# A change to a kernel

A Trainium2 kernel in raw Bass. Each change is traced through the code before it is run; then its result is given, and at the end why.

## The inputs

From the reference program:

~~~python
D_MODEL = 1024
BATCH = 1
SEQ = 256
DEPTH = 2
N_A_LAYERS = DEPTH // 2
N_B_LAYERS = DEPTH - N_A_LAYERS
D_FF = 2816
CONV_WIDTH = 3
N_HEADS = 16
N_KV_GROUPS = 4
HEADS_PER_GROUP = N_HEADS // N_KV_GROUPS
HEAD_DIM = D_MODEL // N_HEADS
N_BRANCH = 3
CMP_BLOCK = 32
CMP_STRIDE = 16
CMP_HIDDEN = 2 * HEAD_DIM
SLC_BLOCK = 64
N_SELECT = 16
WINDOW = 512
Q_BLOCK = 128
N_BUCKETS = 32
MAX_EXACT = N_BUCKETS // 2
MAX_DISTANCE = 4096
EPS = 1e-6
NEG = -1e30
BIG = 1e30
QBLK = 128
NORM_EPS = 1e-6
ROPE_BASE = 10000.0
MAX_POS_OFFSET = 4096
A_HEADS = 8
A_HEAD_DIM = 64
IDX_HEADS = 4
IDX_DIM = 64
DSA_TOPK = 256
A_WIDTH = A_HEADS * A_HEAD_DIM
B_HEADS = 4
B_QK_DIM = 64
B_V_DIM = 128
RET_CHUNK = 128
B_WIDTH = B_HEADS * B_V_DIM
C_HEADS = 4
C_QK_DIM = 64
C_V_DIM = 128
C_WIDTH = C_HEADS * C_V_DIM
D_HEADS = 8
D_NOPE_DIM = 64
D_ROPE_DIM = 32
D_V_DIM = 64
D_Q_LORA = 256
D_KV_LORA = 128
D_WIDTH = D_HEADS * D_V_DIM
EVEN_MIX_WIDTH = A_WIDTH + B_WIDTH
EVEN_IN = sum(EVEN_WIDTHS)
def setup_inputs(seed=0):
    out = dict(first_inputs(seed))
    for name, value in second_inputs(seed + 1).items():
        if name != "x":
            out[name + "_2"] = value
    return out
def setup_inputs(seed=0):
    import zlib
    import numpy as np
    out = dict(_drawn_inputs(seed))
    spreads = {}
    factors = {'ffn2_norm': 3.116,
     'attn_q_norm': 7.746,
     'kv_norm': 5.181,
     'k_norm': 7.448,
     'cmp_pe_k': 4.583,
     'post_norm_2': 3.446,
     'diff_subln_2': 6.727,
     'mla_q_norm_2': 8.0,
     'mla_kv_norm_2': 8.0}
    for name, (base, spread) in spreads.items():
        noise = np.random.default_rng([zlib.crc32(name.encode()), seed]).standard_normal(out[name].shape)
        drawn = base * np.exp(spread * noise) if base else spread * noise
        out[name] = __import__('jax').numpy.asarray(drawn.astype(out[name].dtype))
    for name, factor in factors.items():
        out[name] = (out[name] * factor).astype(out[name].dtype)
    return out
~~~

## The kernel

This version passes the check below. Parts that the changes do not touch are left out, as marked.

~~~python
from contextlib import ExitStack
import numpy as np
import concourse.bass as bass
from concourse import mybir
F32 = mybir.dt.float32
F32R = mybir.dt.float32r
BF16 = mybir.dt.bfloat16
I32 = mybir.dt.int32
ALU = mybir.AluOpType
ACT = mybir.ActivationFunctionType
AX = mybir.AxisListType.X
P = 128
T = 256
D = 1024
KT = D // P
FF = 2816
FC = FF // P
# ... lines 18 to 37 left out
def shape_constants():
# ... lines 39 to 58 left out
    base = np.float32(10000.0)
    fb = base ** (-np.arange(32, dtype=np.float32) / np.float32(32))
    fd = base ** (-np.arange(16, dtype=np.float32) / np.float32(16))
    c[:, C_FRB] = fb[i % 32]
    c[64:96, C_FRD] = fd[np.arange(32) % 16]
    c[:, C_PM] = i >= 31
    starts = list(range(17)) + [23, 32, 46, 64, 91, 128, 182, 256]
    e = np.zeros((33, 2, EW), np.float32)
    for m in range(EW):
        rel = 255 - m
        row = 32
        if rel >= 0:
            row = max(b for b in range(24) if starts[b] <= rel)
        e[row, 0, m] = NEG if row == 32 else 1.0
    e[:, 1, :] = e[:, 0, ::-1]
    return c, e.reshape(33, 2 * EW)
def build(nc, a, out):
    ctx = ExitStack()
    with ctx:
        def sb(name, shape, dt=F32):
            return ctx.enter_context(nc.sbuf_tensor(name, shape, dt))
        sems = {}
        def S(name):
            if name not in sems:
                sems[name] = ctx.enter_context(nc.semaphore(name))
            return sems[name]
        raw_a = sb("raw_a", [P, 2, KT, T])
        raw_b = sb("raw_b", [P, 2, D])
# ... lines 87 to 93 stand in the diff
        t384 = sb("t384", [P, 2, 2, 384])
        tcmp = sb("tcmp", [P, 30 * 16])
        onehot = sb("onehot", [33, 2 * EW])
        rb = sb("rb", [33, 16])
        vecs = arena[:, 11].rearrange("p (a b) -> p a b", a=2)
        par = sb("par", [P, 160])
        gains = par[:, 0:88].rearrange("p (g t) -> p g t", t=KT)
        convw = par[:, 88:112].rearrange("p (w t) -> p w t", t=KT)
        gsub, gmq, gmk, gq, gk = par[:, 112:113], par[:, 113:115], par[:, 115:116], par[:, 116:117], par[:, 117:120]
        pe_kv = par[:, 128:160].rearrange("p (v j) -> p v j", v=2)
        w2k = sb("w2k", [P, P])
        w2v = sb("w2v", [P, 64])
        lamp = sb("lamp", [P, 4, 64])
        lam = sb("lam", [P, 4])
        lamj = sb("lamj", [P, 64])
        posi = arena[:, 10].bitcast(I32)
        angles, turn = (arena[:, 8], arena[:, 12]), arena[:, 9]
        rope = sb("rope", [P, 4, T])
        eps = sb("eps", [P, 1])
        lut = sb("lut", [P, 1])
        rt = sb("rt", [P, 512])
        rstd = sb("rstd", [P, 512])
        tmp = sb("tmp", [P, 2, 512])
        gate_hid = sb("gate_hid", [P, 4, T])
# ... lines 118 to 123 stand in the diff
        sm = sb("sm", [P, NP_, 2])
        rs = sb("rs", [P, NP_, 2])
        gates = sb("gates", [P, 2, 48])
        widx = sb("widx", [P, 2, 4])
        hcmp = sb("hcmp", [P, 2, 60])
        kcT = sb("kcT", [P, 60])
        vc = sb("vc", [NC, T])
        top8 = sb("top8", [P, 8])
        bank = [ctx.enter_context(nc.psum_tensor(f"bank{i}", [P, 512], F32)) for i in range(8)]
        fscr = nc.dram_tensor("bias_rows", (P, 16, BW), F32, kind="Internal").ap()
        def acc(o):
            return bank[o // 2][:, (o % 2) * T:(o % 2 + 1) * T]
        ident = cst[:, C_ID:C_ID + P]
        blk1 = cst[:, C_BLK:C_BLK + P]
        one1 = cst[:, C_ONE:C_ONE + P]
        causal = cst[:, C_M:C_M + 384]
        xn = arena[:, 0:8, :].rearrange("p (a b) c -> p a (b c)", a=2)
        raw = arena[:, 0:4]
        raws = arena[:, 4:8]
        kT = arena[:, 8:12]
        kS = arena[:, 12:16]
        vn = arena[:, 16:20].rearrange("p (r t) c -> p r t c", r=2)
        qT = arena[:, 20:28]
        blk = arena[:, 28:36].rearrange("p a c -> p (a c)")[:, 0:1920].rearrange("p (v j c) -> p v j c", v=2, j=16)
        frow = t384[:, :, :, :].rearrange("p a b c -> p (a b c)")
        sqm = arena[:, 36:44]
        eq, ek = arena[:, 0:4], arena[:, 4:8]
        ev = arena[:, 8:12].rearrange("p (t a) c -> p t (a c)", t=2)
        eg = arena[:, 12:16]
        iq, ik = arena[:, 16:18], arena[:, 18]
        bqk = arena[:, 19:23]
# ... lines 155 to 160 left out
        cq, ck = arena[:, 0:4], arena[:, 4:8]
# ... lines 162 to 169 left out
        MIX = {"nsa": [qT[:, i] for i in range(8)],
               "even": [eq[:, i] for i in range(4)] + [bqk[:, i] for i in range(4)],
               "odd": [cq[:, i] for i in range(4)] + [q96[:, 2 * i] for i in range(4)]}
# ... lines 173 to 178 left out
        def conv_advance(ring):
            s = ring.slot()
            ring.base[s] += 32 * KT
            ring.base[1 - s] += 16 * KT
            ring.n += 2 * KT
        class Ring:
            def __init__(self, tag):
# ... lines 186 to 188 left out
                self.base = [0, 0]
            def wait_free(self, eng, i=0, u=0):
                eng.wait_ge(self.free, self.n + u + 1 + 2 * i)
            def wait_loaded(self, eng, i=0, u=0, parts=1):
                s = self.slot(u)
                eng.wait_ge(self.loaded[s], self.base[s] + 16 * parts * (1 + u // 2) + 16 * parts * i)
            def advance(self, chunks=1, parts=1):
                for c in range(chunks):
                    self.base[self.slot(c)] += 16 * parts
# ... lines 198 to 259 left out
        def _(sp):
            wa, wb = Ring("a"), Ring("b")
            def load_ffn(f):
# ... lines 263 to 273 left out
                staged(sp, FC, load_in, load_out)
                wa.advance(FC, 2)
                wb.advance(FC)
# ... lines 277 to 340 left out
        JOBS = {
# ... lines 342 to 344 left out
            "even": [fm(c, bqk[:, 2 * c:2 * c + 2]) for c in range(2)]
# ... lines 346 to 351 left out
            + [fm(6 + c, bg[:, 2 * c:2 * c + 2], ACT.Silu) for c in range(2)]
# ... lines 353 to 355 left out
            + [fm(14 + c, eg[:, 2 * c:2 * c + 2], ACT.Silu) for c in range(2)],
# ... lines 357 to 360 left out
            + [fm(2 + c, cq[:, 2 * c:2 * c + 2]) for c in range(2)]
            + [fm(4 + c, ck[:, 2 * c:2 * c + 2]) for c in range(2)]
            + [nat(6 + c, 0, T, cv[:, :, c * T:(c + 1) * T]) for c in range(2)]
            + [fm(8 + c, cg[:, 2 * c:2 * c + 2], ACT.Silu) for c in range(2)]
            + [fm(10 + c, dg[:, 2 * c:2 * c + 2], ACT.Silu) for c in range(2)],
# ... lines 366 to 401 left out
        def odd_units():
            units = []
            for h in range(4):
                v = [cv[:, t, h * P:(h + 1) * P] for t in range(2)]
                maps = [full(cq[64 * m:64 * m + 64, h], ck[64 * m:64 * m + 64, h], causal, SQRT_D, v, (0, P),
# ... lines 407 to 432 left out
        def _(pe):
            wb = Ring("b")
            n = dict(rn=0, sq=0, sqn=0, pj=0, ffn=0, hid=0, sa=0)
            mm = nc.tensor.matmul
            pe.sem_inc(wb.free, 2)
            def sum_squares(nacc, w, mat, src=None):
                src = sqs[:, :] if src is None else src
# ... lines 440 to 442 left out
                for t in range(nacc):
                    m = mm(bank[6][:, 0:w], mat, src[:, t * w:(t + 1) * w], start=t == 0, stop=t == nacc - 1)
                m.then_inc(S("ss_ready"), 1)
                n["rn"] += 1
            n["hn"] = 0
            def sum_residual():
                pe.wait_ge(S("rt_ready"), n["rn"])
                for j in range(4):
                    n["sqn"] += 1
                    pe.wait_ge(S("sqn_ready"), n["sqn"])
                    for t in (2 * j, 2 * j + 1):
                        m = mm(bank[6][:, 0:T], one1, sqm[:, t, :], start=t == 0, stop=t == KT - 1)
                m.then_inc(S("ss_ready"), 1)
                n["rn"] += 1
            def norm():
                sum_residual()
                n["hn"] += 4
            def wait_hn(k):
                if k % 2 == 0:
                    pe.wait_ge(S("hn_ready"), n["hn"] - 3 + k // 2)
            def mm3(dst, wh, wl, xh, xl, start, stop):
                mm(dst, wh, xh, start=start, stop=False)
                mm(dst, wh, xl, start=False, stop=False)
                return mm(dst, wl, xh, start=False, stop=stop)
            def open_acc():
                for b in range(4):
                    mm(bank[b][:, :], zero[:, 0:P], zero[:, :], start=True, stop=False)
            def add_rows(i, u, xh, xl, chunks):
                last = isinstance(i, int) and 2 * i + u == chunks - 1
                pe.wait_ge(S("b_lo"), wb.n + u + 3 + 2 * i)
                s = wb.slot(u)
                for o in range(KT):
                    c = slice(o * P, (o + 1) * P)
                    m = mm3(acc(o), wbh[:, s, c], wbl[:, s, c], xh, xl, False, False)
                    if o == KT - 1:
                        m.then_inc(wb.free, 1)
                    if last and o % 2:
                        mm(bank[o // 2][:, :], zero[:, 0:P], zero[:, :], start=False, stop=True
                           ).then_inc(S("acc_ready"), 1)
            def ffn():
                open_acc()
# ... lines 484 to 498 stand in the diff
                    add_rows(i, u, hidh[:, hs, :], hidl[:, hs, :], FC)
                staged(pe, FC, up, down)
                for k in ("ffn", "hid", "sa"):
                    n[k] += FC
                wb.advance(FC)
            def conv():
                open_acc()
                def gates_in(i, u):
                    pe.wait_ge(S("conv_ready"), u + 1 + 2 * i)
                    b = 4 + 2 * (u % 2)
                    for g, dst in enumerate((bank[b][:, 0:T], bank[b][:, T:2 * T], bank[b + 1][:, 0:T])):
                        if g != 1:
                            pe.wait_ge(S("a_lo"), n["sa"] + 2 * u + g // 2 + 1 + 4 * i)
                        s, c = (n["sa"] + g // 2) % 2, slice(g % 2 * P, g % 2 * P + P)
                        for k in range(KT):
                            if i is FIRST and u == 0 and g == 0:
                                wait_hn(k)
                            m = mm3(dst, wah[:, s, k, c], wal[:, s, k, c], hnh[:, k, :], hnl[:, k, :],
                                    k == 0, k == KT - 1)
                        if g == 1:
                            m.then_inc(S("bc_ready"), 1)
                    m.then_inc(S("v_ready"), 1)
                def down(i, u):
                    pe.wait_ge(S("conv_ready"), u + 3 + 2 * i)
                    hs = (n["hid"] + u) % 2
                    add_rows(i, u, hidh[:, hs, :], hidl[:, hs, :], KT)
                staged(pe, KT, gates_in, down)
                n["hid"] += KT
                n["sa"] += 2 * KT
                wb.advance(KT)
            def project(name, between=lambda chunk: None):
                jobs = JOBS[name]
                for idx, (chunk, parts, _) in enumerate(jobs):
                    pe.wait_ge(S("a_lo"), n["sa"] + chunk + 1)
                    b = bank[4 + n["pj"] % 2]
                    s = (n["sa"] + chunk) % 2
                    if n["pj"] >= 2:
                        pe.wait_ge(S("pj_evac"), n["pj"] - 1)
                    for part, (kind, at, cols, m_) in enumerate(parts):
                        for k in range(KT):
                            if idx == 0 and part == 0:
                                wait_hn(k)
                            h, l = cols(wah[:, s, k]), cols(wal[:, s, k])
                            if kind == "F":
                                m = mm3(b[0:m_, at:at + T], h, l, hnh[:, k, :], hnl[:, k, :], k == 0, k == KT - 1)
                            else:
                                t = slice(m_ * P, (m_ + 1) * P)
                                m = mm3(b[:, at:at + h.shape[-1]], hnh[:, k, t], hnl[:, k, t], h, l,
# ... lines 547 to 551 left out
                n["sa"] += len(COLS[name])
            def mix_out():
                open_acc()
                for c in range(KT):
                    add_rows(c // 2, c % 2, hnh[:, c, :], hnl[:, c, :], KT)
                wb.advance(KT)
            def attend(name, between=lambda st: None):
                maps = flat(name)
                M, m0_, u0_ = len(maps), MBASE[name], UBASE[name]
                for st in range(M + LAG + 1):
                    between(st)
                    if st < M:
# ... lines 564 to 568 left out
                        if m["kind"] == "full":
                            mm(b[:, 0:T], m["q"][:, P:T], m["k"], start=True, stop=True)
                            mm(b[:, T:384], m["q"][:, 0:P], m["k"][:, 0:P], start=True, stop=True
                               ).then_inc(S("s_ready"), 1)
                        else:
                            mm(b[:, 0:NC], m["q"][:, 0:P], m["k"], start=True, stop=True)
                            mm(b[:, NC:2 * NC], m["q"][:, P:T], m["k"], start=True, stop=True
# ... lines 576 to 593 left out
                    if st >= LAG + 1:
# ... lines 595 to 604 left out
                        if m["kind"] == "full":
                            mm(o[row:row + dv, 0:T], m["v"][0], pt[:, 0:T], start=first, stop=False)
                            x = mm(o[row:row + dv, P:T], m["v"][1], pt[:, T:384], start=False, stop=last)
                        else:
                            x = mm(o[row:row + dv, 0:T], m["v"], pt[0:NC, 0:T], start=first, stop=last)
# ... lines 610 to 624 left out
                         ).then_inc(S("par_turned"), 1)
            norm()
            ffn()
            norm()
            conv()
            norm()
            ffn()
            norm()
            def kv_between(c):
                if c == 2:
                    pe.wait_ge(S("onehot_loaded"), 32)
                    pe.wait_ge(S("rb_one"), 1)
                    mm(bank[0][0:16, 0:EW], rb[:, :], onehot[:, 0:EW], start=True, stop=True)
                    for i in range(2):
                        for b in range(NC):
                            at = EW + 224 + P * i - 16 * b
                            x = mm(bank[1][:, (i * NC + b) * 16:(i * NC + b + 1) * 16], onehot[:, at:at + P], rb[:, :],
                                   start=True, stop=True)
                    x.then_inc(S("bias_ready"), 1)
                elif c in (3, 5):
                    sum_squares(1, 512, blk1)
            project("kv", kv_between)
            pe.wait_ge(S("cmp_w_loaded"), 32)
            for v in range(2):
                pe.wait_ge(S("blk_ready"), 8 * (v + 1))
                if v == 1:
                    pe.wait_ge(S("rt_ready"), n["rn"])
                for j in range(16):
# ... lines 653 to 660 stand in the diff
                    mm(bank[0][:, 0:60], w2k[:, :], hcmp[:, 0, :], start=True, stop=True)
                    for g in range(4):
                        x = mm(bank[1][0:NC, g * 64:(g + 1) * 64], hcmp[:, 1, g * NC:(g + 1) * NC], w2v[:, :],
                               start=True, stop=True)
                    x.then_inc(S("kc_ready"), 1)
                else:
                    sum_squares(1, 60 if c == 1 else 512, blk1)
            project("q", q_between)
            sum_squares(1, 512, blk1)
            pe.wait_ge(S("nsa_in"), 1)
            pe.wait_ge(S("swap_kT"), 32)
            attend("nsa")
            pe.wait_ge(S("mix_ready"), 1)
            mix_out()
            norm()
            ffn()
            norm()
            def index_scores(heads):
                for h in heads:
                    r = slice(64 * (h % 2), 64 * (h % 2) + 64)
                    if h >= 2:
                        pe.wait_ge(S("relu_ready"), h - 1)
                    for tt in range(2):
                        x = mm(bank[h % 2][:, tt * T:(tt + 1) * T], iq[r, h // 2, tt * P:(tt + 1) * P], ik[r, :],
                               start=True, stop=True)
                    x.then_inc(S("idx_ready"), 1)
            def retention_scores(heads):
                for h in heads:
# ... lines 689 to 693 left out
                    mm(b[:, 0:T], k[:, 0:P], q, start=True, stop=True)
                    mm(b[:, T:384], k[:, P:T], q[:, P:T], start=True, stop=True).then_inc(S("ret_s"), 1)
            def retention_values(heads):
                for h in heads:
# ... lines 698 to 702 left out
                    mm(o[:, 0:T], bv[:, 0, h * P:(h + 1) * P], p[:, 0:T], start=True, stop=False)
                    mm(o[:, P:T], bv[:, 1, h * P:(h + 1) * P], p[:, T:384], start=False, stop=True
                       ).then_inc(S("ret_o"), 1)
            def even_between(c):
                if c == 2:
                    pe.wait_ge(S("pj_evac"), PJ["q"] + 2)
                    for j in range(2):
                        x = mm(bank[2 + j][:, :], cst[:, C_PB:C_PB + P],
                               bqk[:, 2 * j:2 * j + 2, :], start=True, stop=True)
# ... lines 712 to 727 left out
                elif c == 10:
                    pe.wait_ge(S("ret_out"), 4)
                    for j in range(2):
                        x = mm(bank[2 + j][:, :], one1, bqk[:, 2 * j:2 * j + 2, :], start=True, stop=True)
# ... lines 732 to 742 left out
            def odd_between(c):
# ... lines 744 to 747 left out
                elif c == 4:
                    pe.wait_ge(S("pj_evac"), PJ["even"] + 3)
                    mm(bank[7][64:96, 0:T], cst[64:96, C_PD + 64:C_PD + 96], dkr[64:96, :], start=True, stop=True
                       ).then_inc(S("dkr_swap"), 1)
                elif c == 5:
                    pe.wait_ge(S("latent_w_loaded"), 32)
                    pe.wait_ge(S("lat_ready"), 1)
                    for h in range(8):
                        for k in range(2):
                            x = mm(bank[h // 2][0:96, h % 2 * T:(h % 2 + 1) * T], uq[:, k, h * 96:(h + 1) * 96],
# ... lines 758 to 760 left out
                elif c == 6:
# ... lines 762 to 764 left out
                    for tt in range(2):
                        x = mm(bank[6 + tt][:, :], dq[:, 2, tt * P:(tt + 1) * P], vcols, start=True, stop=True)
                    x.then_inc(S("mv_mm"), 1)
                elif c == 7:
                    for h in range(8):
                        if h % 2 == 0:
                            pe.wait_ge(S("q96_evac"), h // 2 + 1)
                        x = mm(bank[h // 2][0:64, h % 2 * T:(h % 2 + 1) * T], ukv[:, h * P:h * P + 64],
# ... lines 773 to 775 left out
                elif c == 9:
                    for j in range(4):
                        pe.wait_ge(S("k96_evac"), j + 1)
                        mm(bank[j][0:96, :], cst[0:96, C_PD:C_PD + 96], q96[0:96, 2 * j:2 * j + 2, :],
# ... lines 780 to 796 left out
        def _(act):
            link = Link(act, "act_link")
            n = dict(rn=0, pj=0, ffn=0, acc=0)
            wa, wb = Ring("a"), Ring("b")
            n["sa"] = 0
# ... lines 802 to 805 left out
            def hi_a(parts=1, w=T, i=0, u=0):
                wa.wait_loaded(act, i, u, parts)
                s = (n["sa"] + u) % 2
                act.activation(wah[:, s, :, 0:w], raw_a[:, wa.slot(u), :, 0:w], ACT.Copy).then_inc(S("a_hi"), 1)
# ... lines 810 to 814 left out
            def first_two(kind):
                if kind == "ffn":
# ... lines 817 to 824 left out
            def conv_hi(i, u, j):
                s, parts = wa.slot(j), 2 - j
                act.wait_ge(wa.loaded[s], wa.base[s] + 16 * parts * (u + 1) + 32 * parts * i)
                act.activation(wah[:, (n["sa"] + j) % 2, :, 0:parts * P], raw_a[:, s, :, 0:parts * P], ACT.Copy
                               ).then_inc(S("a_hi"), 1)
            def squares(srcs):
                dst = sqs[:, :]
# ... lines 832 to 843 left out
            def root(srcs, w, inv):
                squares(srcs)
                take_root(w, inv)
            n["res"] = n["nf"] = 0
            def root_residual(src, wait):
                link(act.activation(lut[:, :], eps[:, :], ACT.Sqrt))
                act.wait_ge(S("ss_ready"), n["rn"])
                for j in range(4):
                    wait(j)
                    act.activation(sqm[:, 2 * j:2 * j + 2, :].rearrange("p t c -> p (t c)"), src(j), ACT.Square
                                   ).then_inc(S("sqn_ready"), 1)
                act.wait_ge(S("ss_ready"), n["rn"] + 1)
                act.wait_ge(S("rt_used"), n["rn"])
                act.activation(rt[:, 0:T], bank[6][:, 0:T], ACT.Sqrt, bias=eps[:, 0:1], scale=1.0 / D
                               ).then_inc(S("rt_ready"), 1)
                n["rn"] += 1
            def norm():
                n["res"] += 1
                root_residual(lambda j: hres[:, 2 * j:2 * j + 2, :].rearrange("p t c -> p (t c)"),
                              lambda j: act.wait_ge(S("res_ready"), 4 * n["res"] - 3 + j))
                split_norm()
            def split_norm():
                act.wait_ge(S("pj_ready"), n["pj"])
                for j in range(4):
                    n["nf"] += 1
                    act.wait_ge(S("nf_ready"), n["nf"])
                    act.activation(hnh[:, 2 * j:2 * j + 2, :], sqm[:, 2 * j:2 * j + 2, :], ACT.Copy
                                   ).then_inc(S("hnh_ready"), 1)
# ... lines 872 to 881 stand in the diff
                with act.Fori(0, FC // 2 - 1) as i:
                    for u in range(2):
                        step(i, u)
                step(FC // 2 - 1, 0, False)
                step(FC // 2 - 1, 1, False, False)
                n["ffn"] += FC
                n["sa"] += FC
                wa.advance(FC, 2)
                wb.advance(FC)
            def conv():
                hi_b()
                def step(i, u, more=True):
                    act.wait_ge(S("bc_ready"), u + 1 + 2 * i)
                    if more:
                        conv_hi(i, u + 1, 0)
                    act.wait_ge(S("v_ready"), u + 1 + 2 * i)
                    act.activation(silu[:, u, :], bank[4 + 2 * u][:, T:2 * T], ACT.Copy).then_inc(S("cgate_ready"), 1)
                    if more:
                        conv_hi(i, u + 1, 1)
                        hi_b(i, u + 1)
                with act.Fori(0, KT // 2 - 1) as i:
                    for u in range(2):
                        step(i, u)
                step(KT // 2 - 1, 0)
                step(KT // 2 - 1, 1, False)
                n["sa"] += 2 * KT
                conv_advance(wa)
                wb.advance(KT)
            def project(name, between=lambda chunk: None):
                jobs = JOBS[name]
                for idx, (chunk, _, evac) in enumerate(jobs):
# ... lines 913 to 915 left out
                    if idx == len(jobs) - 1 or jobs[idx + 1][0] != chunk:
                        if chunk + 2 < len(COLS[name]):
                            hi_a(1, COLS[name][chunk + 2][1], 0, 2)
                        n["sa"] += 1
# ... lines 920 to 955 left out
            first_two("ffn")
# ... lines 957 to 961 left out
            ffn()
# ... lines 963 to 965 left out
            first_two("ffn")
            norm()
            ffn()
# ... lines 969 to 983 left out
            first_two("ffn")
            split_norm()
            for v in range(2):
                act.wait_ge(S("cmp_ready"), v + 1)
                act.activation(hcmp[:, v, :], bank[7 - v][:, 0:60], ACT.Gelu_apprx_tanh).then_inc(S("hcmp_ready"), 1)
            ffn()
# ... lines 990 to 1006 left out
            first_two("ffn")
            norm()
            ffn()
            first_two("even")
            norm()
            def even_between(c):
# ... lines 1013 to 1019 left out
                elif c in (7, 9):
                    for h in ((0, 1) if c == 7 else (2, 3)):
                        act.wait_ge(S("ret_o"), h + 1)
                        act.activation(bqk[:, h, :], bank[6 + h % 2][:, 0:T], ACT.Copy).then_inc(S("ret_out"), 1)
                if c in (12, 13):
                    take_root(512, 1.0 / P)
                if c in (11, 12):
                    j = c - 11
                    act.wait_ge(S("gn_centered"), j + 1)
                    squares([(bqk[:, 2 * j:2 * j + 2, :].rearrange("p t c -> p (t c)"), 512)])
# ... lines 1030 to 1064 left out
            def c_norm(st):
                if st in (C_DONE - 2, C_DONE + 2):
                    j = (st - C_DONE + 2) // 4
                    act.wait_ge(S("c_out"), j + 1)
                    squares([(cq[:, 2 * j:2 * j + 2, :].rearrange("p t c -> p (t c)"), 512)])
# ... lines 1070 to 1075 left out
        def _(v):
            link = Link(v, "dve_link")
            n = dict(rn=0, ffn=0, hid=0, acc=0, sa=0, ra=0)
# ... lines 1079 to 1095 left out
            def lo_a(w=T, i=0, u=0):
                v.wait_ge(S("a_hi"), n["sa"] + u + 1 + 2 * i)
                s = (n["sa"] + u) % 2
                v.tensor_tensor(wal[:, s, :, 0:w], raw_a[:, (n["ra"] + u) % 2, :, 0:w],
                                wah[:, s, :, 0:w].bitcast(F32), ALU.subtract).then_inc(S("a_lo"), 1)
                v.wait_ge(S("a_lo"), n["sa"] + u + 1 + 2 * i)
                v.sem_inc(S("a_free"), 1)
            def first_two(kind):
                for u in range(2):
                    lo_a(T if kind == "ffn" else (T, P)[u] if kind == "conv" else COLS[kind][u][1], 0, u)
            def advance_a(chunks):
                n["sa"] += chunks
                n["ra"] += chunks
            def project(name, between=lambda chunk: None):
                for c in range(len(COLS[name])):
                    if c + 2 < len(COLS[name]):
                        lo_a(COLS[name][c + 2][1], 0, c + 2)
                    between(c)
                advance_a(len(COLS[name]))
            def split(xh, xl, x):
                link(v.tensor_copy(xh, x))
                return v.tensor_tensor(xl, x, xh.bitcast(F32), ALU.subtract)
            def residual(scale):
                for b in range(4):
                    n["acc"] += 1
                    v.wait_ge(S("acc_ready"), n["acc"])
                    h = hres[:, 2 * b:2 * b + 2, :].rearrange("p t c -> p (t c)")
                    v.scalar_tensor_tensor(h, bank[b][:, :], scale, h, ALU.mult, ALU.add
                                           ).then_inc(S("res_ready"), 1)
            def post_residual(g):
                n["acc"] += 4
                v.wait_ge(S("acc_ready"), n["acc"])
                inverse_root(T)
                for j in range(4):
                    for t in range(2):
                        x = v.scalar_tensor_tensor(tmp[:, j % 2, t * T:(t + 1) * T], acc(2 * j + t),
                                                   gains[:, g, 2 * j + t:2 * j + t + 1], rstd[:, 0:T],
                                                   ALU.mult, ALU.mult)
                    link(x)
                    h = hres[:, 2 * j:2 * j + 2, :].rearrange("p t c -> p (t c)")
                    v.tensor_tensor(h, h, tmp[:, j % 2, :], ALU.add).then_inc(S("res_ready"), 1)
# ... lines 1137 to 1144 stand in the diff
                        lo_a(T, i, u + 2)
# ... lines 1146 to 1154 stand in the diff
                n["hid"] += FC
                advance_a(FC)
                WB["n"] += FC
            wb_free = S("b_free")
            WB = dict(n=0)
            def conv():
                link(v.memset(tmp[:, 0, 0:2], 0.0))
                def step(i, u, more=True):
                    c = 2 * i + u
                    hs = (n["hid"] + u) % 2
                    b = 4 + 2 * u
                    ub, y = tmp[:, 0, 0:T + 2], tmp[:, 1, 0:T]
                    if more:
                        lo_conv(i, u + 1, 0)
                    v.wait_ge(S("cgate_ready"), u + 1 + 2 * i)
                    link(v.tensor_tensor(ub[:, 2:T + 2], silu[:, u, :], bank[b + 1][:, 0:T], ALU.mult))
                    link(v.tensor_scalar(y, ub[:, 2:T + 2], convw[:, 2, bass.ds(c, 1)], None, ALU.mult))
                    for w in (1, 0):
                        link(v.scalar_tensor_tensor(y, ub[:, w:w + T], convw[:, w, bass.ds(c, 1)], y,
                                                    ALU.mult, ALU.add))
                    link(v.tensor_tensor(hf[:, hs, :], bank[b][:, 0:T], y, ALU.mult))
                    v.wait_ge(wb_free, WB["n"] + u + 1 + 2 * i)
                    split(hidh[:, hs, :], hidl[:, hs, :], hf[:, hs, :]).then_inc(S("conv_ready"), 1)
                    if more:
                        lo_conv(i, u + 1, 1)
                def lo_conv(i, u, j):
                    at = n["sa"] + 2 * u + j + 1 + 4 * i
                    s, w = (n["sa"] + j) % 2, (2 - j) * P
                    v.wait_ge(S("a_hi"), at)
                    v.tensor_tensor(wal[:, s, :, 0:w], raw_a[:, (n["ra"] + j) % 2, :, 0:w],
                                    wah[:, s, :, 0:w].bitcast(F32), ALU.subtract).then_inc(S("a_lo"), 1)
                    v.wait_ge(S("a_lo"), at)
                    v.sem_inc(S("a_free"), 1)
                base = link.n
                with v.Fori(0, KT // 2 - 1) as i:
                    for u in range(2):
                        link.n = i * 12 + (base + 6 * u)
                        step(i, u)
                link.n = base + 6 * (KT - 2)
# ... lines 1194 to 1198 left out
            def attend(name, between=lambda st: None):
                maps = flat(name)
                M, m0_, u0_ = len(maps), MBASE[name], UBASE[name]
                for st in range(M + LAG + 2):
                    between(st)
                    if st < M:
# ... lines 1205 to 1213 left out
                        if m["kind"] == "full":
                            link(v.scalar_tensor_tensor(pbuf[:, r, :], b[:, 0:384], m["scale"], m["bias"],
                                                        ALU.mult, ALU.add))
                            v.reduce_max(nmx[:, r, 1:2], pbuf[:, r, 0:T], AX, negate=True)
                            v.reduce_max(nmx[:, r, 0:1], pbuf[:, r, T:384], AX, negate=True
                                         ).then_inc(S("max_ready"), 1)
                        else:
                            p = pbuf[:, r, 0:2 * NC].rearrange("p (i n) -> p i n", i=2)
                            link(v.scalar_tensor_tensor(p, b[:, 0:2 * NC].rearrange("p (i n) -> p i n", i=2),
                                                        m["scale"], m["bias"], ALU.mult, ALU.add))
                            v.reduce_max(nmx[:, r, :], p, AX, negate=True).then_inc(S("max_ready"), 1)
# ... lines 1225 to 1238 left out
                    if st >= LAG + 2 and maps[st - LAG - 2][4]:
# ... lines 1240 to 1249 left out
                        if name != "odd" or tile >= 4:
                            v.wait_ge(S("o_evac"), u0_ + ui + 1)
                            last = split(hnh[:, tile, :], hnl[:, tile, :], dst)
# ... lines 1253 to 1272 left out
            first_two("ffn")
            norm(G_FFN1_0)
            v.wait_ge(S("pos_loaded"), 16)
            for ang, col in zip(angles, (C_FRB, C_FRD)):
                link(v.tensor_copy(ang, posi[:, :]))
                link(v.tensor_scalar(ang, ang, cst[:, col:col + 1], None, ALU.mult))
                link(v.tensor_scalar(turn[:, :], ang, 1.0 / (2 * np.pi), MAGIC, ALU.mult, ALU.add))
                link(v.tensor_scalar(turn[:, :], turn[:, :], -MAGIC, None, ALU.add))
                for part in (PI_A, PI_B, PI_C):
                    link(v.scalar_tensor_tensor(ang, turn[:, :], -part, ang, ALU.mult, ALU.add))
# ... lines 1283 to 1285 left out
            for i in range(2):
# ... lines 1287 to 1289 left out
                link(v.tensor_scalar(c, c, -2.0, 1.0, ALU.mult, ALU.add))
            ffn()
# ... lines 1292 to 1295 left out
            first_two("ffn")
            residual(1.0)
            norm(G_FFN2_0)
            ffn()
# ... lines 1300 to 1313 left out
            first_two("ffn")
            ffn()
# ... lines 1316 to 1336 left out
            first_two("ffn")
            residual(1.0)
            norm(G_FFN2_1)
            ffn()
# ... lines 1341 to 1343 left out
            def rotate(i):
                link(v.tensor_tensor(rot[:, i, :], bank[2 + i // 2][:, i % 2 * T:(i % 2 + 1) * T], rope[:, 1, :],
                                     ALU.mult))
                link(v.tensor_tensor(tmp[:, 0, 0:T], bqk[:, i, :], rope[:, 0, :], ALU.mult))
                return link(v.tensor_tensor(rot[:, i, :], rot[:, i, :], tmp[:, 0, 0:T], ALU.add))
            def index_sums(heads):
                for h in heads:
                    v.wait_ge(S("relu_ready"), h + 1)
                    for tt in range(2):
                        if h == 0:
                            x = v.tensor_scalar(score[:, tt, :], relus[0][:, tt, :], widx[:, tt, 0:1], None, ALU.mult)
                        else:
                            x = v.scalar_tensor_tensor(score[:, tt, :], relus[h % 2][:, tt, :], widx[:, tt, h:h + 1],
                                                       score[:, tt, :], ALU.mult, ALU.add)
# ... lines 1358 to 1365 left out
            def group_norm(j):
                inverse_root(512)
                r2 = bqk[:, 2 * j:2 * j + 2, :].rearrange("p t c -> p (t c)")
# ... lines 1369 to 1372 left out
            def best(tt, rounds):
                lo, w = SPANS[tt]
                s_ = score[:, tt, 0:w]
                if rounds.start == 0:
                    link(v.tensor_tensor(s_, s_, causal[:, lo:lo + w], ALU.add))
# ... lines 1378 to 1380 left out
                if rounds.stop == TOPK // 8:
                    d_ = dmask[:, lo:lo + w]
                    link(v.tensor_scalar(d_, s_, -2e38, NEG, ALU.is_gt, ALU.mult))
                    link(v.tensor_tensor(d_, d_, causal[:, lo:lo + w], ALU.add))
            HALF = TOPK // 16
            def even_between(c):
# ... lines 1387 to 1396 left out
                    v.wait_ge(S("pj_evac"), PJ["q"] + 5)
                    index_sums((0, 1))
                elif c == 5:
                    decay((0, 1))
                elif c == 6:
                    index_sums((2, 3))
                elif c == 7:
                    decay((2, 3))
                elif c == 8:
                    best(1, range(0, HALF))
                elif c == 9:
                    best(1, range(HALF, 2 * HALF))
                elif c == 10:
                    v.wait_ge(S("gn_sum"), 1)
                    for j in range(2):
                        r2 = bqk[:, 2 * j:2 * j + 2, :].rearrange("p t c -> p (t c)")
                        link(v.scalar_tensor_tensor(r2, bank[2 + j][:, :], -1.0 / P, r2, ALU.mult, ALU.add))
                        v.sem_inc(S("gn_centered"), 1)
                elif c == 11:
                    best(0, range(0, HALF))
                elif c == 12:
                    v.wait_ge(S("pj_evac"), PJ["q"] + 9)
                    group_norm(0)
                elif c == 13:
                    group_norm(1)
                elif c == 14:
                    best(0, range(HALF, 2 * HALF))
            project("even", even_between)
# ... lines 1425 to 1432 stand in the diff
            first_two("odd")
            post_residual(G_POST_0)
            norm(G_PRE_1)
            r = slice(64, 96)
            def rotate_queries(j):
                v.wait_ge(S("q96_swap"), j + 1)
                for t in range(2):
                    h = 2 * j + t
                    link(v.tensor_tensor(tmp[r, 0, 0:T], bank[j][r, t * T:(t + 1) * T], rope[r, 3, :], ALU.mult))
                    link(v.tensor_tensor(q96[r, h, :], q96[r, h, :], rope[r, 2, :], ALU.mult))
                    link(v.tensor_tensor(q96[r, h, :], q96[r, h, :], tmp[r, 0, 0:T], ALU.add))
            def odd_between(c):
                if c == 0:
                    v.wait_ge(S("lamp_loaded"), 16)
                    for i in range(2):
                        link(v.tensor_tensor(lamj[:, :], lamp[:, 2 * i, :], lamp[:, 2 * i + 1, :], ALU.mult))
                        link(v.reduce_sum(lam[:, i:i + 1], lamj[:, :], AX))
                    v.sem_inc(S("lam_in"), 1)
                elif c == 2:
                    inverse_root(T)
                    for t in range(2):
                        x = v.scalar_tensor_tensor(dq[:, t, :], dq[:, t, :], gmq[:, t:t + 1], rstd[:, 0:T],
                                                   ALU.mult, ALU.mult)
                    link(x)
                elif c == 3:
                    inverse_root(T)
                    v.scalar_tensor_tensor(dq[:, 2, :], dq[:, 2, :], gmk[:, 0:1], rstd[:, 0:T], ALU.mult, ALU.mult
                                           ).then_inc(S("lat_ready"), 1)
                elif c == 4:
                    v.wait_ge(S("dkr_swap"), 1)
                    link(v.tensor_tensor(tmp[r, 0, 0:T], bank[7][r, 0:T], rope[r, 3, :], ALU.mult))
                    v.sem_inc(S("dkr_turned"), 1)
                    link(v.tensor_tensor(tmp[r, 1, 0:T], dkr[r, :], rope[r, 2, :], ALU.mult))
                    for h in range(8):
                        x = v.tensor_tensor(k96[r, h, :], tmp[r, 0, 0:T], tmp[r, 1, 0:T], ALU.add)
                    link(x)
                elif c in (9, 10):
                    for j in ((0, 1) if c == 9 else (2, 3)):
                        rotate_queries(j)
            project("odd", odd_between)
            v.wait_ge(S("lam_exp"), 1)
            for i in range(2):
                x = v.tensor_scalar(lam[:, 2 + i:3 + i], lam[:, 1:2], lam[:, 0:1], -LAM_INIT, ALU.subtract, ALU.add)
            link(x)
            v.wait_ge(S("pj_evac"), PJ["odd"])
            v.wait_ge(S("mv_evac"), 2)
            v.sem_inc(S("odd_in"), 1)
            def c_norm(st):
                if st in (C_DONE - 3, C_DONE + 1):
                    v.wait_ge(S("o_evac"), UBASE["odd"] + (2 if st < C_DONE else 4))
                    v.sem_inc(S("c_out"), 1)
                if st in (C_DONE + 1, C_DONE + 5):
                    j = (st - C_DONE - 1) // 4
                    inverse_root(512)
                    c2 = cq[:, 2 * j:2 * j + 2, :].rearrange("p t c -> p (t c)")
                    g2 = cg[:, 2 * j:2 * j + 2, :].rearrange("p t c -> p (t c)")
# ... lines 1489 to 1496 stand in the diff
            for j in range(4):
                half, tt = j // 2, j % 2
                v.wait_ge(S("y_ready"), j + 1)
                v.tensor_copy(xn[:, tt, half * 512:(half + 1) * 512], bank[4 + tt][:, :]).then_inc(S("y_copied"), 1)
        @block.gpsimd
        def _(g):
            g.sem_inc(S("b_lo"), 2)
            n = dict(hn=0, b=0)
            def norm():
                for j in range(4):
                    n["hn"] += 1
                    g.wait_ge(S("hnh_ready"), n["hn"])
                    t = slice(2 * j, 2 * j + 2)
                    g.tensor_tensor(hnl[:, t, :], sqm[:, t, :], hnh[:, t, :].bitcast(F32), ALU.subtract
                                    ).then_inc(S("hn_ready"), 1)
            def lo_b(i=0, u=0):
                g.wait_ge(S("b_hi"), n["b"] + u + 1 + 2 * i)
                s = (n["b"] + u) % 2
                g.tensor_tensor(wbl[:, s], raw_b[:, s], wbh[:, s].bitcast(F32), ALU.subtract
                                ).then_inc(S("b_lo"), 1)
            def rows(chunks_):
                chunks(g, chunks_, lo_b)
                n["b"] += chunks_
            g.memset(rb[32:33, :], 1.0).then_inc(S("rb_one"), 1)
            g.dma_start(onehot[:, :], a["onehot"]).then_inc(S("onehot_loaded"), 16)
            g.dma_start(rb[0:32, :], a["rel_bias"]).then_inc(S("onehot_loaded"), 16)
            g.wait_ge(S("rb_one"), 1)
            g.dma_start(lamp[:, :, :], a["diff_lambda_2"].to_broadcast([P, 4, 64])).then_inc(S("lamp_loaded"), 16)
            norm()
            rows(FC)
# ... lines 1527 to 1529 left out
            rows(FC)
# ... lines 1531 to 1536 left out
            for w in range(2):
                for gr in range(4):
                    for b in range(2):
# ... lines 1540 to 1545 left out
                        g.tensor_tensor(blk[r, w, :, gr * NC:(gr + 1) * NC], t, e, ALU.add
# ... lines 1547 to 1578 left out
            rows(FC)
# ... lines 1580 to 1582 left out
            rows(FC)
# ... lines 1584 to 1606 left out
~~~

## The check

Each version is built for the chip and then run in the instruction-level simulator with its race detector on. The run must end, and the outputs must be finite and agree with the reference within bounds. A version can fail by a data race, a semaphore race, a deadlock, NaN or inf, wrong values, a read of memory that it has not written, or a refusal by the build. The simulator fills memory that was never written with NaN and refuses most reads of bytes that still belong to an earlier tile. The race detector takes semaphore waits and drains, with what follows from them, as order. Queue order serves between TensorE's matmuls and transposes, except in the row-tile case below; on another engine it does not order a compute instruction's write after an earlier compute instruction's read, whatever the distance. It also counts as data races, when nothing orders them, two engines on one PSUM bank and 32-partition quadrant, reads included; two matmuls from different row tiles of one tiling mode into one bank and quadrant; and two Pool instructions in which different Q7 cores both read or both write the same 16 partitions, the cores being counted from each operand's start partition. A wait on an engine's compute instruction covers its earlier compute instructions. Most reads of SBUF or PSUM bytes last written under another tensor's name are refused, padding included.

## Change 1, to the kernel above

~~~diff
--- before.py
+++ after.py
@@ -87,7 +87,8 @@
         wah, wal = sb("wah", [P, 2, KT, T], F32R), sb("wal", [P, 2, KT, T], F32R)
         wbh, wbl = sb("wbh", [P, 2, D], F32R), sb("wbl", [P, 2, D], F32R)
         hres = sb("hres", [P, KT, T])
-        hnh, hnl = sb("hnh", [P, KT, T], F32R), sb("hnl", [P, KT, T], F32R)
+        hn = sb("hn", [P, KT, 2, T], F32R)
+        hnh, hnl = hn[:, :, 0, :], hn[:, :, 1, :]
         sqs = sb("sqs", [P, 512])
         cst = sb("cst", [P, C_W])
         arena = sb("arena", [P, 44, T])
@@ -118,6 +119,7 @@
         silu, hf = gate_hid[:, 0:2], gate_hid[:, 2:4]
         hidh, hidl = sb("hidh", [P, 2, T], F32R), sb("hidl", [P, 2, T], F32R)
         zero = sb("zero", [P, 512], BF16)
+        gsum = sqs[:, :].rearrange("p (g c) -> p g c", g=2)
         pbuf = sb("pbuf", [P, NP_, 384])
         ptb = sb("ptb", [P, 2, 384])
         nmx = sb("nmx", [P, NP_, 2])
@@ -484,15 +486,16 @@
                 def up(i, u):
                     pe.wait_ge(S("a_lo"), n["sa"] + u + 1 + 2 * i)
                     pe.wait_ge(S("hid_ready"), n["ffn"] + u + 1 + 2 * i)
-                    s, b = (n["sa"] + u) % 2, bank[4 + (n["ffn"] + u) % 2]
+                    s, b = (n["sa"] + u) % 2, 4 + (n["ffn"] + u) % 2
                     for g in range(2):
                         c = slice(g * P, (g + 1) * P)
                         for k in range(KT):
                             if i is FIRST and u == 0 and g == 0:
                                 wait_hn(k)
-                            m = mm3(b[:, g * T:(g + 1) * T], wah[:, s, k, c], wal[:, s, k, c],
-                                    hnh[:, k, :], hnl[:, k, :], k == 0, k == KT - 1)
-                    m.then_inc(S("gu_ready"), 1)
+                            mm(bank[b + 2 * g][:, :], wah[:, s, k, c], hn[:, k], start=k == 0, stop=False)
+                            m = mm(bank[b + 2 * g][:, 0:T], wal[:, s, k, c], hnh[:, k, :], start=False,
+                                   stop=k == KT - 1)
+                        m.then_inc(S("gu_ready"), 1)
                 def down(i, u):
                     pe.wait_ge(S("hid_ready"), n["ffn"] + u + 3 + 2 * i)
                     hs = (n["hid"] + u) % 2
@@ -653,8 +656,8 @@
                     x = mm(bank[7 - v][:, 0:60], w1s[v][:, j, :], blk[:, v, j, :], start=j == 0, stop=j == 15)
                 x.then_inc(S("cmp_ready"), 1)
             n["hn"] += 4
+            pe.wait_ge(S("hcmp_ready"), 2)
             ffn()
-            pe.wait_ge(S("hcmp_ready"), 2)
             norm()
             def q_between(c):
                 if c == 0:
@@ -872,10 +875,11 @@
             def ffn():
                 hi_b()
                 def step(i, u, more_a=True, more_b=True):
-                    act.wait_ge(S("gu_ready"), n["ffn"] + u + 1 + 2 * i)
-                    act.activation(silu[:, (n["ffn"] + u) % 2, :], bank[4 + (n["ffn"] + u) % 2][:, 0:T], ACT.Silu
+                    act.wait_ge(S("gsum_ready"), n["ffn"] + u + 1 + 2 * i)
+                    act.activation(silu[:, (n["ffn"] + u) % 2, :], gsum[:, 0, :], ACT.Silu
                                    ).then_inc(S("silu_ready"), 1)
                     if more_a:
+                        act.wait_ge(S("gu_ready"), 2 * n["ffn"] + 2 * u + 2 + 4 * i)
                         hi_a(2, T, i, u + 2)
                     if more_b:
                         hi_b(i, u + 1)
@@ -1137,8 +1141,16 @@
             def ffn():
                 def step(i, u, more=True):
                     hs, gs = (n["hid"] + u) % 2, (n["ffn"] + u) % 2
+                    for g in range(2):
+                        v.wait_ge(S("gu_ready"), 2 * n["ffn"] + 2 * u + g + 1 + 4 * i)
+                        x = v.tensor_reduce(gsum[:, g, :], bank[4 + 2 * g + gs][:, :].rearrange(
+                            "p (x c) -> p c x", x=2), AX, ALU.add)
+                        if g == 0:
+                            x.then_inc(S("gsum_ready"), 1)
+                        else:
+                            link(x)
                     v.wait_ge(S("silu_ready"), n["ffn"] + u + 1 + 2 * i)
-                    link(v.tensor_tensor(hf[:, hs, :], silu[:, gs, :], bank[4 + gs][:, T:2 * T], ALU.mult))
+                    link(v.tensor_tensor(hf[:, hs, :], silu[:, gs, :], gsum[:, 1, :], ALU.mult))
                     v.wait_ge(wb_free, WB["n"] + u + 1 + 2 * i)
                     split(hidh[:, hs, :], hidl[:, hs, :], hf[:, hs, :]).then_inc(S("hid_ready"), 1)
                     if more:
@@ -1146,9 +1158,9 @@
                 base = link.n
                 with v.Fori(0, FC // 2 - 1) as i:
                     for u in range(2):
-                        link.n = i * 4 + (base + 2 * u)
+                        link.n = i * 6 + (base + 3 * u)
                         step(i, u)
-                link.n = base + 2 * (FC - 2)
+                link.n = base + 3 * (FC - 2)
                 for u in range(2):
                     step(FC // 2 - 1, u, False)
                 n["ffn"] += FC
@@ -1425,8 +1437,7 @@
             v.wait_ge(S("pj_evac"), PJ["even"])
             for j in range(2):
                 t2 = slice(4 + 2 * j, 6 + 2 * j)
-                split(hnh[:, t2, :].rearrange("p t c -> p (t c)"), hnl[:, t2, :].rearrange("p t c -> p (t c)"),
-                      bqk[:, 2 * j:2 * j + 2, :].rearrange("p t c -> p (t c)"))
+                split(hnh[:, t2, :], hnl[:, t2, :], bqk[:, 2 * j:2 * j + 2, :])
             v.sem_inc(S("dsa_in"), 1)
             attend("even").then_inc(S("mix_ready"), 1)
             mix_rest()
@@ -1489,8 +1500,7 @@
                     link(v.scalar_tensor_tensor(c2, c2, gsub[:, 0:1], rstd[:, :], ALU.mult, ALU.mult))
                     link(v.scalar_tensor_tensor(c2, c2, 1.0 - LAM_INIT, g2, ALU.mult, ALU.mult))
                     t2 = slice(2 * j, 2 * j + 2)
-                    split(hnh[:, t2, :].rearrange("p t c -> p (t c)"), hnl[:, t2, :].rearrange("p t c -> p (t c)"),
-                          c2)
+                    split(hnh[:, t2, :], hnl[:, t2, :], cq[:, 2 * j:2 * j + 2, :])
             attend("odd", c_norm).then_inc(S("mix_ready"), 1)
             mix_rest()
             post_residual(G_POST_1)
~~~

### Trace

1. The hunks, in order.
- `hnh`, `hnl` become views of one F32R tensor `hn [P, KT, 2, T]`.
- `gsum` is a [P, 2, 256] view of `sqs`.
- PE `up`: gate goes to bank 4 or 5 and up to bank 6 or 7, two matmuls per k, with one `gu_ready` increment per g.
- PE: the wait `hcmp_ready >= 2` moves ahead of `ffn()`.
- ACT `step`: waits `gsum_ready`, reads `gsum[:, 0]`, and waits `gu_ready` before `hi_a`.
- DVE `step`: two `tensor_reduce` from PSUM into `gsum`, one more link, and the product reads `gsum[:, 1]`.
- DVE loop: link constants 4/2 become 6/3.
- Two `split` calls take three-dimensional operands.

2. Layout. `hn` takes 8*2*256*4 = 16384 bytes per partition, and the old pair took 2*8192, so space is unchanged. `hnh[:, k, :]` is 256 contiguous elements with a k step of 512. The ACT copy writes `hnh[:, 2j:2j+2, :]` from an equally shaped `sqm` slice, and Pool's subtract uses [P, 2, T] throughout. Nothing printed still merges t and c on these views: both such calls are rewritten, and `cq[:, 2*j:2*j+2, :]` is the memory of `c2`. The link on the last `c2` write still precedes that split.

3. Arithmetic. For each k, `wah` times `hn[:, k]` gives Wh·xh in columns 0:256 and Wh·xl in 256:512. The second matmul adds Wl·xh into 0:256. The reduce over x with view "p (x c) -> p c x" adds column c and column 256+c. That totals the same three products that `mm3` formed. Output [P, 256] matches input [P, 256, 2] reduced along X. The argument order of `tensor_reduce` appears on no other printed line; `reduce_max` does put the axis third.

4. PSUM flags. Is the upper half damaged by the narrow matmul? At k=0 the wide matmul starts and covers all 512 columns, one full bank. The Trainium skill's PSUM page says a first matmul clears the bits of the whole bank in its quadrants and later ones add where the bit is set. No second start occurs until the bank is reused. The final stop names only 0:T, while 256:512 is read too. Attention likewise opens 0:T, stops on P:T and reads all, and a stop changes nothing in the bits. F32R moving width is 512, at the limit. The output is 2-D against a 3-D moving operand, with 512 elements on both sides.

5. Bank trips within one FFN. Chunk 0 uses 4 and 6, chunk 1 uses 5 and 7, chunk 2 uses 4 and 6. PE chunk c waits `hid_ready >= n+c+1`, and `down` for chunk c waits n+c+3. The latter means c+1 completions, so the offset is 2 and `up(c)` requires chunks 0..c-2 complete. DVE increments `hid_ready` on the split after both reduces, so chunk 2's writes to 4 and 6 follow chunk 0's reads. Chunk 20 against 18 is alike. While DVE reads bank 4, PE may write 6, 5 or 7, all other banks.

6. `gu_ready` values. With n=0, chunk 0 yields 1 and 2, chunk 1 yields 3 and 4, chunk 21 yields 43 and 44. DVE waits 2n+2u+g+1+4i: at i=0,u=0 this is 1,2; at i=5,u=1 it is 23,24 for chunk 11; at i=10,u=1 it is 43,44. ACT waits 2n+2u+2+4i, the second increment. The next FFN has n=22 and starts at 45. One engine makes all increments, in order.

7. Weight slot reuse. ACT `hi_a(..., u+2)` overwrites `wah[s]` after both groups of that chunk, by its new wait. DVE's `lo_a(T, i, u+2)` follows its own wait for g=1, so PE has also finished with `wal[s]`.

8. `gsum` is single. Can DVE overwrite half 0 before ACT reads it? In chunk c DVE waits `silu_ready >= n+c+1`, which follows ACT's read; chunk c+1's reduce comes after. Half 1 is read by the product, which is linked, before the next reduce. The g=1 reduce is linked before the product reads it. `silu[:, gs]` is rewritten only after a later `gsum_ready`, which DVE issues past its earlier linked product.

9. `gsum` shares `sqs` with the norm squares. Before an FFN, PE's last read of `sqs` precedes its matmul carrying `gu_ready`, for which DVE waits, and matmuls complete in order. ACT's squares writes come before the corresponding `ss_ready`. After an FFN, ACT writes `sqs` only after a norm whose `res_ready` waits follow DVE's accumulator read, hence its last product and ACT's last Silu. Same tensor name, so no ownership refusal.

10. Bank 6 is also the norm bank. ACT's Sqrt read of it leads through `rt_ready`, DVE's normalisation, `nf_ready`, `hnh_ready` and Pool's `hn_ready` to PE's `wait_hn` in g=0. Chunk 0's g=1 write follows. The next norm's bank-6 matmul waits `sqn_ready`, behind the residual and all reduces. Bank 7 after convolution was read by DVE before `conv_ready`, hence before the accumulators.

11. Compression FFN. ACT's Gelu reads banks 7 and 6 after `split_norm`, so `hn_ready` alone would not cover it. The moved `hcmp_ready >= 2` stands before `ffn()`, closing both. Does the move lock? ACT runs `first_two`, `split_norm`, Gelu, then its FFN; Gelu needs `cmp_ready`, already issued by PE, and the norm pieces need finished projections. No printed line on that path waits on a matmul of the new FFN. DVE's left-out lines before it cannot be checked.

12. Link count. Per chunk: `link(x)`, the product, the link in `split`, so 3. Trip i=1,u=0 gives base+6; twenty loop chunks give base+60 = base+3*(22-2). These agree.

13. Progress at chunk 0. PE g=0 gives 1, DVE reduces, ACT runs Silu; PE g=1 gives 2, DVE reduces and meets `silu_ready`, ACT's `hi_a` proceeds. The g=0 reduce precedes DVE's Silu wait, so no cycle forms.

14. Weighing. The riskiest access is PE's write of banks 6 and 7 after the Gelu reads; `pe.wait_ge(S("hcmp_ready"), 2)` before `ffn()` closes it. Residual risk lies in `tensor_reduce` arguments and left-out uses of `hnh` or `sqs`. No fault is met on the printed lines, so a pass is forecast.

Verdict before the run: it passes the check (chance of passing: 86 in 100).

### Result

The version failed with a data race.

~~~text
RaceCondition: Single-core race (core 0)
WRITE(wah) without proper synchronization with prior op READ(wah) which is PE instruction #3231, but this WRITE is only synchronized with PE instructions through #3230.
Prior Instruction I-1511 :  PE Matmult out=[dt.float32@bank7_set:[[512, 128], [1, 512]]] in=[dt.float32r@hn_set:[[4096, 128], [1, 512]], dt.float32r@wah_set+2176:[[4096, 128], [1, 128]]] start_tensor_calc=True stop_tensor_calc=False tile_size=(128, 128) tile_position=(0, 0) 
Current Instruction I-6259 : ACT Activation wait:S[a_loaded1]>=848 out=[dt.float32r@wah_set+2048:[[4096, 128], [1, 2048]]] in=[dt.float32@raw_a_set+2048:[[4096, 128], [1, 2048]], 0, 1, 0] func=ActivationFunctionType.Copy  update:S[a_hi]++1
~~~

## Trying a fix

PE #3231 is the g=1, k=0 matmul into bank 7, reading `wah` slot 1 at offset 2176. ACT's write of that slot is ordered only through #3230, the end of g=0. The count 848 is 352 + 128 + 352 + 16: two FFNs and a convolution, then the second kv chunk. So the reader is chunk 21 of the second FFN. There `more_a` is False, the new `gu_ready` wait is skipped, and `gsum_ready` covers only g=0. The replaced wait, on every chunk, covered both halves. Chunk 20's slot is safe behind chunk 21's g=0. The repair must make ACT wait for the second `gu_ready` of the last chunk too. Lifting the wait out of `if more_a:` does so for every FFN and every phase that follows it.

~~~diff
--- before.py
+++ after.py
@@ -879,6 +879,6 @@
                     act.activation(silu[:, (n["ffn"] + u) % 2, :], gsum[:, 0, :], ACT.Silu
                                    ).then_inc(S("silu_ready"), 1)
+                    act.wait_ge(S("gu_ready"), 2 * n["ffn"] + 2 * u + 2 + 4 * i)
                     if more_a:
-                        act.wait_ge(S("gu_ready"), 2 * n["ffn"] + 2 * u + 2 + 4 * i)
                         hi_a(2, T, i, u + 2)
                     if more_b:
~~~

At i=10, u=1 the wait asks for 2n+44, PE's g=1 increment of chunk 21, so every read of `wah` precedes the next phase's copies. The wait stands after Silu, and PE's g=1 group needs nothing further from ACT, so no cycle forms. No count changes. The remaining risk is a second fault in later phases that this race hid, such as a left-out use of `sqs` or `hnh`; a pass is more likely. Chance of passing: 87 in 100.

The patched version passed the check.

The pass confirms that the last chunk's missing wait was the fault and that the check met no second one; the patched version was not run on a chip. The patch cures it. Chunk 20 also takes the wait, which its slot did not need, so `hi_b` there now stands behind that chunk's `g=1`. A wait after the last step alone would do. That the kv stage follows in ACT rests on left-out lines.

## Why change 1 failed

The deciding rule, in the message and in the Trainium skill's architecture page, is that engines run independently and need a semaphore between them. `a_loaded` counts loads into `raw_a`, not PE's reads of `wah`. Before the change, each step opened with an unconditional `gu_ready` wait, raised once after both groups. A chip could load overwritten weights for the up half; not run.

The trace in hindsight. Step 7 stopped short: "ACT `hi_a(..., u+2)` overwrites `wah[s]` after both groups of that chunk, by its new wait." That is true, but only of the `hi_a` inside the loop. The printed tail passes `False` for chunks 20 and 21, and the trace never followed ACT from there into the next stage's copies, which reuse the same slots.

Step 6 is loose as well. Its formula "2n+2u+2+4i, the second increment" is right, but ACT executed that wait only for chunks 0 to 19, with n=0 up to the value 40, never 42 or 44. The old first line of `step`, a `gu_ready` wait with no condition, against the new indented one, showed this before the run. In the patched version the wait reaches 44.

Step 13 checks progress only at chunk 0, so it could not expose the tail. Step 14 ranked the banks 6 and 7 reuse as riskiest and missed the weight slot. Its sentence "No fault is met on the printed lines" is false: the diff and the printed tail show that the last step skips the only wait that covers its `g=1`.

To carry over. When an engine's unconditional wait moves under a loop flag, and the wait left outside the flag covers less than the old one did, run the last trips with the flag false and follow that engine to its next write of the shared slot, in the stage after the loop.
